# A change to a kernel

A Trainium2 kernel in Tile for eight cores. Each change is traced through the code before it is run; then its result is given, and at the end why.

## The inputs

From the reference program:

~~~python
D_MODEL = 1024
BATCH = 1
SEQ = 1024
DEPTH = 1
A_WIDTH = 256
A_GROUPS = 4
A_GDIM = A_WIDTH // A_GROUPS
CHUNK = 128
B_WIDTH = 256
POOL_WINDOWS = (2, 4, 8, 16)
B_GROUPS = len(POOL_WINDOWS)
B_GDIM = B_WIDTH // B_GROUPS
C_HEADS = 4
C_HEAD_DIM = 64
C_VDIM = 2 * C_HEAD_DIM
C_QK_WIDTH = C_HEADS * 2 * C_HEAD_DIM
C_V_WIDTH = C_HEADS * C_VDIM
Q_BLOCK = 128
N_BUCKETS = 32
MAX_EXACT = 16
MAX_DISTANCE = 128
IN_COLS = 2 * A_WIDTH + B_WIDTH + 2 * C_QK_WIDTH + C_V_WIDTH
N_BRANCH = 3
D_FF = 2816
CONV_WIDTH = 3
EPS = 1e-6
kernel_name = 'hybrid_gated_parallel_block'
_drawn_inputs = setup_float32
def setup_float32(seed: int = 0) -> dict:
    key = jax.random.key(0)
    ks = jax.random.split(key, 24)
    L, D = DEPTH, D_MODEL
    def nrm(k, shape, scale):
        return jax.random.normal(k, shape, jnp.float32) * scale
    def gain(k, shape):
        return 1.0 + nrm(k, shape, 0.05)
    return {
        'x': nrm(ks[0], (BATCH, SEQ, D), 1.0),
        'attn_norm_g': gain(ks[1], (L, D)),
        'w_in': nrm(ks[2], (L, D, IN_COLS), D ** -0.5),
        'w_gate': nrm(ks[3], (L, D, N_BRANCH * D), D ** -0.5),
        'b_gate': nrm(ks[4], (L, N_BRANCH * D), 0.01),
        'sgu_ln_g': gain(ks[5], (L, A_WIDTH)),
        'sgu_ln_b': nrm(ks[6], (L, A_WIDTH), 0.01),
        'sgu_w': nrm(ks[7], (L, A_GROUPS, CHUNK, CHUNK), CHUNK ** -0.5),
        'sgu_b': gain(ks[8], (L, A_GROUPS, CHUNK)),
        'proj_a': nrm(ks[9], (L, A_WIDTH, D), A_WIDTH ** -0.5),
        'pool_w': nrm(ks[10], (L, B_GROUPS, B_GDIM, B_GDIM), B_GDIM ** -0.5),
        'pool_scale': gain(ks[11], (L, B_WIDTH)),
        'proj_b': nrm(ks[12], (L, B_WIDTH, D), B_WIDTH ** -0.5),
        'diff_lam': nrm(ks[13], (L, 4, C_HEAD_DIM), 0.1),
        'diff_subln_g': gain(ks[14], (L, C_VDIM)),
        'proj_c': nrm(ks[15], (L, C_V_WIDTH, D), C_V_WIDTH ** -0.5),
        'w_out': nrm(ks[16], (L, D, D), D ** -0.5),
        'ffn_norm_g': gain(ks[17], (L, D)),
        'w_up': nrm(ks[18], (L, D, 2 * D_FF), D ** -0.5),
        'conv_w': nrm(ks[19], (L, CONV_WIDTH, D_FF), CONV_WIDTH ** -0.5),
        'conv_b': nrm(ks[20], (L, D_FF), 0.01),
        'w_down': nrm(ks[21], (L, D_FF, D), D_FF ** -0.5),
        'rel_bias': nrm(ks[22], (N_BUCKETS, C_HEADS), 0.5),
        'final_norm_g': gain(ks[23], (D,)),
    }
def setup_float32(seed=0):
    import zlib
    import numpy as np
    out = dict(_drawn_inputs(seed))
    spreads = {}
    factors = {'b_gate': 8.0,
     'sgu_ln_g': 4.987,
     'sgu_ln_b': 59.285,
     'sgu_b': 3.891,
     'pool_scale': 2.778,
     'diff_lam': 8.0,
     'diff_subln_g': 2.968,
     'conv_b': 24.651,
     'ffn_norm_g': 3.481}
    for name, (base, spread) in spreads.items():
        noise = np.random.default_rng([zlib.crc32(name.encode()), seed]).standard_normal(out[name].shape)
        drawn = base * np.exp(spread * noise) if base else spread * noise
        out[name] = jnp.asarray(drawn.astype(out[name].dtype))
    for name, factor in factors.items():
        out[name] = (out[name] * factor).astype(out[name].dtype)
    return out
def setup_inputs():
    return {k: jnp.asarray(v).astype(jnp.bfloat16) for k, v in setup_float32(0).items()}
~~~

## The kernel

This version passes the check below. Parts that the changes do not touch are left out, as marked.

~~~python
import math
import ml_dtypes
import numpy as np
import concourse.bass as bass
from concourse import mybir
from concourse.kernels.custom_comms.operand import DstId, remote_transfer
from concourse.libnrt import PhysicalAddress, logical_to_physical_core_id
from concourse.replica_groups import get_dma_mask_from_physical
BF = mybir.dt.bfloat16
F32 = mybir.dt.float32
ACT = mybir.ActivationFunctionType
ALU = mybir.AluOpType
AX = mybir.AxisListType
GROUP = [list(range(8))]
NBF = ml_dtypes.bfloat16
# ... lines 16 to 23 stand in the diff
        "conv_b": (None, "hbm"),
    }
def _bucket(r):
    n = max(r, 0)
    if n < 16:
        return n
    v = 16 + int(np.float32(np.log(np.float32(n) / np.float32(16))) / np.float32(math.log(8.0)) * np.float32(16))
    return min(v, 31)
def _consts():
    cb = np.zeros((128, 448), np.float32)
    cb[:, 0:128] = np.eye(128)
    for r in range(128):
        cb[63 - r % 64, 128 + r] = 1.0
    cb[:, 256:384] = np.triu(np.ones((128, 128)))
    for r in range(128):
        cb[r, 384 + r % 64] = 1.0
    oh = np.zeros((2, 33, 512), np.float32)
    for j in range(2):
        for side in range(2):
            for b in range(2):
                delta = 0 if side == 0 else 64 * (2 * j - 1)
                for n in range(127):
                    r = 128 * (1 - b) + delta + 63 - n
                    col = (side * 2 + b) * 128 + n
                    if r < 0:
                        oh[j, 32, col] = 1.0
                    else:
                        oh[j, _bucket(r), col] += 1.0
                        oh[j, 31, col] -= 1.0
    pc = np.zeros((8, 128, 40), np.float32)
    wins = (2, 4, 8, 16)
    for c in range(8):
        for p in range(128):
            for blk in range(2):
                w = wins[2 * blk + p // 64]
                for t in range(16):
                    pc[c, p, blk * 16 + t] = w / min(t + 1, w) if c == 0 else 1.0
                pc[c, p, 37 + blk] = 1.0 / w
            pc[c, p, 32] = 0.0 if c == 0 else 1.0
            odd = c % 2 == 1
            pc[c, p, 33] = 1.0 if odd else 0.0
            pc[c, p, 34] = 1.0 if (not odd and c > 0) else 0.0
            pc[c, p, 35] = 1.0 if (odd and c > 1) else 0.0
            pc[c, p, 36] = 0.0 if odd else 1.0
            pc[c, p, 39] = 0.125
    return cb.astype(NBF), oh.astype(NBF), pc
def _peer(arm, r):
    return logical_to_physical_core_id(arm.logical - arm.logical % 8 + r, arm.node_id_4)
def _mask(arm, a, b):
    return get_dma_mask_from_physical(_peer(arm, a), _peer(arm, b))
def _bits(m):
    return bin(m).count("1")
def kernel(tc, ins, outs):
    nc = tc.nc
    out = outs[0]
    V, S, G, T = nc.vector, nc.scalar, nc.gpsimd, nc.tensor
    cb_np, oh_np, pc_np = _consts()
    cb_d = nc.inline_tensor(cb_np)
    oh_d = nc.inline_tensor(oh_np)
    pc_d = nc.inline_tensor(pc_np)
    pid = nc.partition_id()
    def send(cc, arm, r, dst_rank, src, dst):
        me = arm.logical % 8
        pa = PhysicalAddress.from_phys(_peer(arm, dst_rank))
        m = _mask(arm, me, dst_rank)
        return remote_transfer(dst_ids=[DstId(rid=pa.rid, pnc=pa.pnc)], dma_engine_mask=m, remote_sem=r.sem, src=src, dst=dst)
    def a2a(dst, src):
        with tc.collective(replica_groups=GROUP, shared_outs=[dst[:]], sems=1, alternate_barrier_sems=True) as cc:
            (r,) = cc.sems
            inc = cc.remote_dma_broadcast_einops(dst[:], src[:], remote_sem=r, rearrange="R p S f -> S p R f")
            cc.wait_inc(r, inc, acquire=[dst[:]])
    def pair(dst, src):
        with tc.collective(replica_groups=GROUP, shared_outs=[dst[:]], sems=1, alternate_barrier_sems=True) as cc:
            (r,) = cc.sems
            for arm in tc.SwitchCoreId([mybir.EngineType.Pool], n=128):
                me = arm.logical % 8
                cc.remote_dma_fused([send(cc, arm, r, me ^ 1, src[:], dst[:])])
# ... lines 101 to 115 stand in the diff
        tc.sbuf_pool(name="wt", bufs=1) as wt,
        tc.sbuf_pool(name="sb", bufs=1) as sb,
        tc.sbuf_pool(name="sb2", bufs=2) as sb2,
# ... lines 119 to 132 stand in the diff
        tri = cb[:, 256:384]
        e2 = cb[:, 384:448]
        mhalf = sb.tile([128, 8], F32, name="mhalf")
        warm = sb.tile([128, 1], F32, name="warm")
        ones = sb.tile([1, 128], BF, name="ones")
        V.memset(mhalf[:], -0.5)
        V.memset(warm[:], 1.0)
        V.memset(ones[:], 1.0)
        G.tensor_tensor(warm[:], warm[:], mhalf[:, 0:1], op=ALU.pow)
        wab = [wt.tile([128, 4, 768], BF, name=f"wab{i}") for i in range(2)]
        w_in = ins["w_in"][0].rearrange("(k p) n -> p k n", p=128)
# ... lines 144 to 213 stand in the diff
            rr = sb.tile([rows, 1], F32, name=f"rr_{name}")
            S.activation(junk[0:rows, :], x_ap, ACT.Square, scale=1.0 / 32.0, accum_out=ss[:])
            G.tensor_scalar(ss[:], ss[:], eps, None, op0=ALU.add)
            G.tensor_tensor(rr[:], ss[:], mhalf[0:rows, 0:1], op=ALU.pow)
            return rr
# ... lines 219 to 255 stand in the diff
                V.tensor_copy(hkt[:, 2 * q : 2 * q + 2, :].rearrange("p k (r t) -> p k r t", r=8), hav[:, :, 2 * q : 2 * q + 2, :].rearrange("p r k t -> p k r t"))
            pps = mt([128, 61], BF)
            T.transpose(pps[:], prB[0:61, :], cb[0:61, 0:61])
            pT = sb.tile([128, 61], F32, name="pT")
            V.tensor_copy(pT[:], pps[:])
            fgn, bgt, psc = pT[:, 0:8], pT[:, 8:14], pT[:, 14:16]
            cw, cbias = pT[:, 17:50], pT[:, 50:61]
            hbg = sb.tile([128, 6], F32, name="hbg")
            V.tensor_scalar(hbg[:], bgt, 0.5, None, op0=ALU.mult)
            sg = sb.tile([128, 1], F32, name="sg")
            V.tensor_scalar(sg[:], pT[:, 16:17], 0.8, None, op0=ALU.mult)
            rvp = mt([1, 512])
            T.matmul(rvp[:], lhsT=relb[:], rhs=oh[:], start=True, stop=True)
            rvs = sb.tile([1, 512], BF, name="rvs")
            V.tensor_copy(rvs[:], rvp[:])
            rvd = dr.tile([1, 512], BF, name="rvd")
            nc.gpsimd.dma_start(rvd[:], rvs[:])
            hank = sb.tile([64, 4, 64], BF, name="hank")
            rvap = rvd[:]
            nc.gpsimd.dma_start(hank[:], bass.AP(tensor=rvap.tensor, offset=rvap.offset, ap=[[1, 64], [128, 4], [1, 64]]))
            def wabk(k, a, b):
                return wab[k // 4][:, k % 4, a:b]
# ... lines 278 to 289 stand in the diff
            mv = sb.tile([128, 2], F32, name="mv")
            V.bn_stats(st[:], vg[:])
            V.bn_aggr(mv[:], st[:])
            vr = sb.tile([128, 1], F32, name="vr")
            G.tensor_scalar(vr[:], mv[:, 1:2], 1e-5, None, op0=ALU.add)
            G.tensor_tensor(vr[:], vr[:], mhalf[:, 0:1], op=ALU.pow)
            V.tensor_scalar(vg[:], vg[:], mv[:, 0:1], vr[:, 0:1], op0=ALU.subtract, op1=ALU.mult)
# ... lines 297 to 327 stand in the diff
            wsT = sb.tile([128, 4, 128], BF, name="wsT")
            V.tensor_tensor(wsT[:], wsp[:], tri.unsqueeze(1).broadcast_to([128, 4, 128]), op=ALU.mult)
            mp = mt([128, 4, 128])
            T.matmul(mp[:].rearrange("p g t -> p (g t)"), lhsT=ones[:], rhs=bs[:], start=True, stop=False)
            for g in range(4):
                T.matmul(mp[:, g, :], lhsT=vn[:, 128 * (g // 2) : 128 * (g // 2) + 128], rhs=wsT[:, g, :], start=False, stop=g == 3)
            yaT = sb.tile([128, 2, 128], BF, name="yaT")
            mpv = mp[:].rearrange("p (b g) t -> p b g t", g=2)
            for g in range(2):
                p0, p1 = 64 * g, 64 * g + 64
                V.tensor_tensor(yaT[p0:p1], uT[p0:p1], mpv[p0:p1, :, g, :], op=ALU.mult)
            kvo = ea.tile([128, 1024], BF, name="kvo")
            kvp = ea.tile([128, 1024], BF, name="kvp")
            kp = mt([128, 512])
            for k in range(8):
                T.matmul(kp[:], lhsT=wqkv[:, 1, k, :], rhs=hav[:, :, k, :], start=k == 0, stop=k == 7)
            V.tensor_copy(kvo[:, 0:512], kp[:])
            vvp = mt([128, 4, 128])
            for m in range(4):
# ... lines 347 to 353 stand in the diff
            qbd = ea.tile([128, 8, 128], BF, name="qbd", tag="h_sb")
            V.memset(qbd[0:64, :, 64:128], 0.0)
            V.memset(qbd[64:128, :, 0:64], 0.0)
# ... lines 357 to 362 stand in the diff
            lsum = sb.tile([128, 2], F32, name="lsum")
            V.tensor_reduce(lsum[:], lpr[:], axis=AX.X, op=ALU.add)
            lexp = sb.tile([128, 2], F32, name="lexp")
            S.activation(lexp[:], lsum[:], ACT.Exp)
            cvec = sb.tile([128, 1], F32, name="cvec")
            V.memset(cvec[:], 1.0)
            V.tensor_scalar(cvec[64:128, :], lexp[64:128, 1:2], lexp[64:128, 0:1], 0.2, op0=ALU.subtract, op1=ALU.subtract)
            ysend = ea.tile([128, 8, 64], BF, name="ysend")
            yc = ea.tile([128, 8, 64], BF, name="yc")
# ... lines 372 to 386 stand in the diff
                    T.matmul(sp[:, side, 0:n], lhsT=qbd[:, i, :], rhs=kvs[side][:, 0:n], start=True, stop=False)
                    if i == 0:
# ... lines 389 to 463 stand in the diff
            for n in range(2):
                for k in range(8):
                    T.matmul(xo[:, n, :], lhsT=mg[:, k, :], rhs=wo[k // 2][:, k % 2, 512 * n : 512 * n + 512], start=k == 0, stop=k == 7)
                V.scalar_tensor_tensor(x1[:, 512 * n : 512 * n + 512], xo[:, n, :], 0.5, x_sb[:, 512 * n : 512 * n + 512], op0=ALU.mult, op1=ALU.add)
            r2 = rms(x1[:], 128, "f", 1024)
            h2 = sb.tile([128, 1024], BF, name="h2")
            V.tensor_scalar(h2[:], x1[:], r2[:, 0:1], None, op0=ALU.mult)
            tp2 = mt([128, 8, 128], BF)
            for k in range(8):
                T.transpose(tp2[:, k, :], h2[:, 128 * k : 128 * k + 128], ident)
            hO = sb.tile([128, 8, 128], BF, name="hO")
            hP = sb.tile([128, 8, 128], BF, name="hP")
            V.tensor_tensor(hO[:], tp2[:], fgn.unsqueeze(2).broadcast_to([128, 8, 128]), op=ALU.mult)
# ... lines 477 to 480 left out
            with tc.collective(replica_groups=GROUP, shared_outs=[hP[:], rec[:]], sems=1, alternate_barrier_sems=True) as cc:
                (r,) = cc.sems
                for arm in tc.SwitchCoreId([mybir.EngineType.Pool], n=128):
                    me = arm.logical % 8
                    tr = [send(cc, arm, r, me ^ 1, hO[:], hP[:])]
                    if me % 2 == 1:
                        for d in (me + 1, me + 2):
                            if d < 8:
                                tr.append(send(cc, arm, r, d, hl[:], rec[:]))
                    n = _bits(_mask(arm, me ^ 1, me))
                    if me >= 2:
                        n += _bits(_mask(arm, me - 1 if me % 2 == 0 else me - 2, me))
                    for t_ in tr:
                        cc.remote_dma_fused([t_])
                    cc.wait_inc(r, n, acquire=[hP[:], rec[:]])
        with tc.tile_pool(name="la", bufs=1, reuse_waits="tile") as la:
# ... lines 497 to 500 left out
            V.tensor_scalar(th[:, 0], hP[:, :, 126:128], pc[:, 33:34], None, op0=ALU.mult)
            V.scalar_tensor_tensor(hx[:, :, 0:2], rec[:], pc[:, 34:35], th[:, 0], op0=ALU.mult, op1=ALU.add)
            V.tensor_scalar(th[:, 1], hO[:, :, 126:128], pc[:, 36:37], None, op0=ALU.mult)
            V.scalar_tensor_tensor(hx[:, :, 130:132], rec[:], pc[:, 35:36], th[:, 1], op0=ALU.mult, op1=ALU.add)
            gu = la.tile([128, 11, 2, 128], BF, name="gu")
            with (
                tc.tile_pool(name="psA", bufs=1, space=bass.MemoryType.PSUM, reuse_waits="tile") as psA,
                tc.tile_pool(name="psG", bufs=2, space=bass.MemoryType.PSUM, reuse_waits="tile") as psG,
            ):
                dacc = [[psA.tile([128, 512], F32, name=f"da{b}{n}") for n in range(2)] for b in range(2)]
                def down(f, blk, n):
                    gi = min(f // 2, 4)
                    T.matmul(dacc[blk][n][:], lhsT=gu[:, f, blk, :], rhs=wdn[gi][:, f - 2 * gi, 512 * n : 512 * n + 512], start=f == 0, stop=f == 10)
                for f in range(11):
                    gi = min(f // 2, 4)
                    fo = 128 * (f - 2 * gi)
                    gp = psG.tile([128, 260], F32, name="gp")
                    uq = psG.tile([128, 2, 128], F32, name="uq")
                    for k in range(8):
                        T.matmul(gp[:], lhsT=wup[gi][0][:, k, fo : fo + 128], rhs=hx[:, k, :], start=k == 0, stop=k == 7)
                    for k in range(8):
                        T.matmul(uq[:], lhsT=wup[gi][1][:, k, fo : fo + 128], rhs=hx[:, k, :].rearrange("p (b t) -> p b t", b=2)[:, :, 2:130], start=k == 0, stop=k == 7)
                    gv = gp[:].rearrange("p (b t) -> p b t", b=2)
                    cv = sb2.tile([128, 2, 128], F32, name="cv")
                    S.activation(cv[:], gv[:, :, 2:130], ACT.Identity, scale=cw[:, 22 + f : 23 + f], bias=cbias[:, f : f + 1])
                    V.scalar_tensor_tensor(cv[:], gv[:, :, 1:129], cw[:, 11 + f : 12 + f], cv[:], op0=ALU.mult, op1=ALU.add)
                    V.scalar_tensor_tensor(cv[:], gv[:, :, 0:128], cw[:, f : f + 1], cv[:], op0=ALU.mult, op1=ALU.add)
                    ge = sb2.tile([128, 2, 128], F32, name="ge")
                    S.activation(ge[:], cv[:], ACT.Gelu)
                    V.tensor_tensor(gu[:, f], uq[:], ge[:], op=ALU.mult)
# ... lines 531 to 538 left out
                S.activation(part[:, 512:1024], dacc[1][1][:], ACT.Copy)
                pair(prec, part)
# ... lines 541 to 543 left out
                V.tensor_tensor(x1[:], x1[:], prec[:], op=ALU.add)
                y = la.tile([128, 1024], F32, name="y")
                for n in range(2):
                    sl = slice(512 * n, 512 * n + 512)
# ... lines 548 to 553 left out
            with tc.collective(replica_groups=GROUP, shared_outs=[gat[:]], sems=1, alternate_barrier_sems=True) as cc:
                (r,) = cc.sems
                for arm in tc.SwitchCoreId([mybir.EngineType.Pool], n=128):
                    me = arm.logical % 8
                    if me == 0:
                        tot = sum(_bits(_mask(arm, s, 0)) for s in range(1, 8))
                        cc.wait_entry_barrier(synchronizes=[gat[:]])
                        cc.wait_inc(r, tot, acquire=[gat[:]])
# ... lines 562 to 566 left out
~~~

## The check

Each version is built for the chip and then run in the instruction-level simulator with its race detector on. The run must end, and the outputs must be finite and agree with the reference within bounds. A version can fail by a data race, a semaphore race, a deadlock, NaN or inf, wrong values, a read of memory that it has not written, or a refusal by the build. The simulator fills memory that was never written with NaN and refuses most reads of bytes that still belong to an earlier tile. Tile gives a tile its slot at its first write; tiles of one tag take their slots in the order in which the code first writes them, while other ready work may be reordered; a deadlock over slots is found when the kernel is built. The race detector takes semaphore waits and drains, with what follows from them, as order. Queue order serves between TensorE's matmuls and transposes, except in the row-tile case below; on another engine it does not order a compute instruction's write after an earlier compute instruction's read, whatever the distance. It also counts as data races, when nothing orders them, two engines on one PSUM bank and 32-partition quadrant, reads included; two matmuls from different row tiles of one tiling mode into one bank and quadrant; and two Pool instructions in which different Q7 cores both read or both write the same 16 partitions, the cores being counted from each operand's start partition. A wait on an engine's compute instruction covers its earlier compute instructions. Most reads of SBUF or PSUM bytes last written under another tensor's name are refused, padding included.

## Change 1, to the kernel above

~~~diff
--- before.py
+++ after.py
@@ -16,8 +16,7 @@
 NEG = -1e30
 def input_shard_spec():
     return {
-        "w_gate": (None, None, ("core_a", "core_b")),
-        "b_gate": (None, ("core_a", "core_b")),
+        "x": (None, ("core_a", "core_b", "hbm"), None),
         "rel_bias": (None, ("core_a", "core_b")),
         "w_down": (None, "hbm", None),
         "conv_w": (None, None, "hbm"),
@@ -101,15 +100,20 @@
                 n = _bits(_mask(arm, me, me ^ 1))
             cc.wait_inc(r, n, acquire=[dst[:]])
     loads = []
-    def load(dst, src, gate=3):
-        i = nc.sync.dma_start(dst, src)
-        if len(loads) >= gate:
+    def after(i, *deps):
+        for d in deps:
             tc.add_manual_dep(
                 i.ins,
-                loads[-gate].ins.name,
+                d.ins.name,
                 mybir.DependencyInfo(mybir.DependencyClass.Sync, mybir.DependencyReason.DATA),
                 reason="load pacing",
             )
+    def load(dst, src, gate=2, dep=None):
+        i = nc.sync.dma_start(dst, src)
+        if dep is not None:
+            after(i, dep)
+        if len(loads) >= gate:
+            after(i, loads[-gate])
         loads.append(i)
         return i
     with (
@@ -119,14 +123,12 @@
         tc.tile_pool(name="dr", bufs=1, space=bass.MemoryType.DRAM) as dr,
     ):
         x_sb = sb.tile([128, 1024], BF, name="x_sb")
-        xh_sb = sb.tile([16, 1024], BF, name="xh_sb")
         cb = sb.tile([128, 448], BF, name="cb")
         prA = sb.tile([8, 128], BF, name="prA")
         prB = sb.tile([72, 128], BF, name="prB")
         pc = sb.tile([128, 40], F32, name="pc")
-        nc.sync.dma_start(x_sb[:], ins["x"][0, bass.ds(pid * 128, 128), :])
+        nc.sync.dma_start(x_sb[:], ins["x"][0])
         nc.scalar.dma_start(cb[:], cb_d[:])
-        nc.sync.dma_start(xh_sb[:], ins["x"][0, bass.ds(((pid + 7) % 8) * 128 + 112, 16), :])
         nc.scalar.dma_start(prA[:], ins["attn_norm_g"].rearrange("o (k p) -> (o k) p", p=128))
         ident = cb[:, 0:128]
         jmat = cb[0:64, 128:256]
@@ -144,70 +146,77 @@
         for i in range(2):
             load(wab[i][:], w_in[:, 4 * i : 4 * i + 4, 0:768])
         wqkv = wt.tile([128, 3, 8, 128], BF, name="wqkv")
-        for i in (1, 2, 0):
-            load(wqkv[:, i, :, :], w_in[:, :, bass.ds((pid // 2) * 128 + (768 + 512 * i), 128)])
-        nc.gpsimd.dma_start(pc[:], pc_d[bass.ds(pid, 1), :, :].rearrange("o p f -> (o p) f"))
+        head = pid // 2
+        def load_qkv(i, **kw):
+            load(wqkv[:, i, :, :], w_in[:, :, bass.ds(head * 128 + (768 + 512 * i), 128)], **kw)
+        load_qkv(1)
+        load_qkv(2)
         sguw = sb.tile([128, 4, 128], BF, name="sguw")
-        nc.gpsimd.dma_start(sguw[:], ins["sgu_w"][0].rearrange("g t s -> t g s"))
+        nc.scalar.dma_start(sguw[:], ins["sgu_w"][0].rearrange("g t s -> t g s"))
         lng = sb.tile([128, 256], BF, name="lng")
         lnb = sb.tile([128, 256], BF, name="lnb")
-        nc.gpsimd.dma_start(lng[:], ins["sgu_ln_g"][0:1, :].partition_broadcast(128))
-        nc.gpsimd.dma_start(lnb[:], ins["sgu_ln_b"][0:1, :].partition_broadcast(128))
+        nc.scalar.dma_start(lng[:], ins["sgu_ln_g"][0:1, :].partition_broadcast(128))
+        nc.scalar.dma_start(lnb[:], ins["sgu_ln_b"][0:1, :].partition_broadcast(128))
         bs = sb.tile([1, 512], BF, name="bs")
-        nc.gpsimd.dma_start(bs[:], ins["sgu_b"].rearrange("o g t -> o (g t)"))
+        nc.scalar.dma_start(bs[:], ins["sgu_b"].rearrange("o g t -> o (g t)"))
+        nc.sync.dma_start(pc[:], pc_d[bass.ds(pid, 1), :, :].rearrange("o p f -> (o p) f"))
         pwd = sb.tile([128, 2, 128], BF, name="pwd")
         V.memset(pwd[:], 0.0)
-        for g in range(4):
-            q = 64 * (g % 2)
-            nc.gpsimd.dma_start(pwd[q : q + 64, g // 2, q : q + 64], ins["pool_w"][0, g])
+        pwv = ins["pool_w"][0].rearrange("(b g) c d -> g c b d", g=2)
+        for g in range(2):
+            q = 64 * g
+            nc.sync.dma_start(pwd[q : q + 64, :, q : q + 64], pwv[g])
+        nc.sync.dma_start(prB[0:8, :], ins["ffn_norm_g"].rearrange("o (k p) -> (o k) p", p=128))
+        bgv = ins["b_gate"].rearrange("o (k p) -> (o k) p", p=128)
+        for br in range(3):
+            nc.sync.dma_start(prB[8 + 2 * br : 10 + 2 * br, :], bgv[bass.ds(head * 2 + 8 * br, 2), :])
+        nc.sync.dma_start(prB[14:16, :], ins["pool_scale"].rearrange("o (k p) -> (o k) p", p=128))
+        nc.sync.dma_start(prB[16:17, :], ins["diff_subln_g"][:, :])
+        nc.sync.dma_start(prB[17:50, :], ins["conv_w"].rearrange("o w (f p) -> (o w f) p", p=128))
+        nc.sync.dma_start(prB[50:61, :], ins["conv_b"].rearrange("o (f p) -> (o f) p", p=128))
         relb = sb.tile([33, 1], BF, name="relb")
         V.memset(relb[:], NEG)
-        nc.gpsimd.dma_start(relb[0:32, :], ins["rel_bias"][:, :])
+        nc.sync.dma_start(relb[0:32, :], ins["rel_bias"][:, :])
         oh = sb.tile([33, 512], BF, name="oh")
-        nc.gpsimd.dma_start(oh[:], oh_d[bass.ds(pid % 2, 1), :, :].rearrange("o p f -> (o p) f"))
+        nc.sync.dma_start(oh[:], oh_d[bass.ds(pid % 2, 1), :, :].rearrange("o p f -> (o p) f"))
         dl = sb.tile([128, 256], BF, name="dl")
-        nc.gpsimd.dma_start(dl[:], ins["diff_lam"].rearrange("o a d -> o (a d)").partition_broadcast(128))
-        nc.gpsimd.dma_start(prB[0:8, :], ins["ffn_norm_g"].rearrange("o (k p) -> (o k) p", p=128))
-        nc.gpsimd.dma_start(prB[8:14, :], ins["b_gate"].rearrange("o (k p) -> (o k) p", p=128))
-        nc.gpsimd.dma_start(prB[14:16, :], ins["pool_scale"].rearrange("o (k p) -> (o k) p", p=128))
-        nc.gpsimd.dma_start(prB[16:17, :], ins["diff_subln_g"][:, :])
-        nc.gpsimd.dma_start(prB[17:50, :], ins["conv_w"].rearrange("o w (f p) -> (o w f) p", p=128))
-        nc.gpsimd.dma_start(prB[50:61, :], ins["conv_b"].rearrange("o (f p) -> (o f) p", p=128))
-        fg = sb.tile([128, 1024], BF, name="fg")
-        nc.gpsimd.dma_start(fg[:], ins["final_norm_g"].rearrange("(o d) -> o d", o=1).partition_broadcast(128))
+        nc.sync.dma_start(dl[:], ins["diff_lam"].rearrange("o a d -> o (a d)").partition_broadcast(128))
         wg = [wt.tile([128, 8, 256], BF, name=f"wg{i}") for i in range(3)]
-        wgv = ins["w_gate"][0].rearrange("(k p) n -> p k n", p=128)
-        for i in range(3):
-            load(wg[i][:], wgv[:, :, 256 * i : 256 * i + 256])
         pall = wt.tile([128, 8, 1024], BF, name="pall")
         pa, pb, pcw = pall[:, 0:2, :], pall[:, 2:4, :], pall[:, 4:8, :]
-        load(pa, ins["proj_a"][0].rearrange("(k p) n -> p k n", p=128))
-        load(pb, ins["proj_b"][0].rearrange("(k p) n -> p k n", p=128))
-        pcv = ins["proj_c"][0].rearrange("(k p) n -> p k n", p=128)
-        for i in range(2):
-            load(pcw[:, 2 * i : 2 * i + 2, :], pcv[:, 2 * i : 2 * i + 2, :])
         wo = [wt.tile([128, 2, 1024], BF, name=f"wo{i}") for i in range(4)]
-        wov = ins["w_out"][0].rearrange("(k p) n -> p k n", p=128)
-        for i in range(4):
-            load(wo[i][:], wov[:, 2 * i : 2 * i + 2, :])
-        wupv = ins["w_up"][0].rearrange("(k p) n -> p k n", p=128)
+        fg = sb.tile([128, 1024], BF, name="fg")
+        par = pid % 2
         wup = []
         wdn = []
-        wdv = ins["w_down"][0].rearrange("(f p) n -> p f n", p=128)
-        par = pid % 2
         fgroups = [(0, 2), (2, 2), (4, 2), (6, 2), (8, 3)]
-        wd_groups = [(0, 2), (2, 2), (4, 2), (6, 2), (8, 3)]
-        for gi, (f0, nf) in enumerate(fgroups):
-            pairt = []
-            for half in range(2):
-                tag = {2: ("wg0", "wg1"), 4: ("wab0", "wab1")}.get(gi, (f"wup{gi}_0", f"wup{gi}_1"))[half]
-                w = wt.tile([128, 8, 128 * nf], BF, name=f"wup{gi}_{half}", tag=tag)
-                load(w[:], wupv[:, :, bass.ds(par * 1408 + (2816 * half + 128 * f0), 128 * nf)])
-                pairt.append(w)
-            wup.append(pairt)
-            wd = wt.tile([128, nf, 1024], BF, name=f"wdn{gi}")
-            load(wd[:], wdv[:, f0 : f0 + nf, :])
-            wdn.append(wd)
+        def load_rest(dep):
+            load_qkv(0, dep=dep)
+            wgv = ins["w_gate"][0].rearrange("(k p) n -> p k n", p=128)
+            for i in range(3):
+                load(wg[i][:], wgv[:, :, bass.ds(head * 256 + 1024 * i, 256)])
+            load(pa, ins["proj_a"][0].rearrange("(k p) n -> p k n", p=128))
+            load(pb, ins["proj_b"][0].rearrange("(k p) n -> p k n", p=128))
+            pcv = ins["proj_c"][0].rearrange("(k p) n -> p k n", p=128)
+            for i in range(2):
+                load(pcw[:, 2 * i : 2 * i + 2, :], pcv[:, 2 * i : 2 * i + 2, :])
+            wov = ins["w_out"][0].rearrange("(k p) n -> p k n", p=128)
+            for i in range(4):
+                load(wo[i][:], wov[:, 2 * i : 2 * i + 2, :])
+            wupv = ins["w_up"][0].rearrange("(k p) n -> p k n", p=128)
+            wdv = ins["w_down"][0].rearrange("(f p) n -> p f n", p=128)
+            for gi, (f0, nf) in enumerate(fgroups):
+                pairt = []
+                for half in range(2):
+                    tag = {2: ("wg0", "wg1"), 4: ("wab0", "wab1")}.get(gi, (f"wup{gi}_0", f"wup{gi}_1"))[half]
+                    w = wt.tile([128, 8, 128 * nf], BF, name=f"wup{gi}_{half}", tag=tag)
+                    load(w[:], wupv[:, :, bass.ds(par * 1408 + (2816 * half + 128 * f0), 128 * nf)])
+                    pairt.append(w)
+                wup.append(pairt)
+                wd = wt.tile([128, nf, 1024], BF, name=f"wdn{gi}")
+                load(wd[:], wdv[:, f0 : f0 + nf, :])
+                wdn.append(wd)
+            nc.sync.dma_start(fg[:], ins["final_norm_g"].rearrange("(o d) -> o d", o=1).partition_broadcast(128))
         def rms(x_ap, rows, name, n_out, eps=1e-6):
             junk = sb.tile([128, 1024], BF, name="junk", tag="junk")
             ss = sb.tile([rows, 1], F32, name=f"ss_{name}")
@@ -219,37 +228,38 @@
         with (
             tc.sbuf_pool(name="ea", bufs=1) as ea,
             tc.psum_pool(name="psS", bufs=2) as psS,
-            tc.psum_pool(name="psM", bufs=4) as psM,
+            tc.psum_pool(name="psM", bufs=3) as psM,
+            tc.psum_pool(name="psG", bufs=1) as psGt,
         ):
             def mt(shape, dt=F32):
                 return psM.tile(shape, dt, name="m", tag="m")
+            def gt(shape, dt=F32):
+                return psGt.tile(shape, dt, name="g", tag="g")
             gps = mt([128, 8], BF)
             T.transpose(gps[:], prA[:], cb[0:8, 0:8])
             ag = sb.tile([128, 8], F32, name="ag")
             V.tensor_copy(ag[:], gps[:])
             h_sb = ea.tile([128, 1024], BF, name="h_sb")
-            hh_sb = ea.tile([16, 1024], BF, name="hh_sb")
             rr = rms(x_sb[:], 128, "a", 1024)
             V.tensor_scalar(h_sb[:], x_sb[:], rr[:, 0:1], None, op0=ALU.mult)
-            rh = rms(xh_sb[:], 16, "h", 1024)
-            V.tensor_scalar(hh_sb[:], xh_sb[:], rh[:, 0:1], None, op0=ALU.mult)
-            hT = sb.tile([128, 8, 144], BF, name="hT")
-            tp = mt([128, 8, 128], BF)
-            for k in range(8):
-                T.transpose(tp[:, k, :], h_sb[:, 128 * k : 128 * k + 128], ident)
-            V.tensor_tensor(hT[:, :, 16:144], tp[:], ag[:].unsqueeze(2).broadcast_to([128, 8, 128]), op=ALU.mult)
-            tph = mt([128, 8, 16], BF)
-            for k in range(8):
-                T.transpose(tph[:, k, :], hh_sb[:, 128 * k : 128 * k + 128], cb[0:16, 0:16])
-            V.tensor_tensor(hT[:, :, 0:16], tph[:], ag[:].unsqueeze(2).broadcast_to([128, 8, 16]), op=ALU.mult)
+            hT = sb.tile([128, 8, 128], BF, name="hT")
             hsend = ea.tile([128, 8, 512], BF, name="hsend")
             hall = ea.tile([128, 8, 512], BF, name="hall")
+            hsv = hsend[:].rearrange("p s (k t) -> p s k t", k=8)
+            for q in range(2):
+                ks = slice(4 * q, 4 * q + 4)
+                tp = mt([128, 4, 128], BF)
+                for k in range(4):
+                    T.transpose(tp[:, k, :], h_sb[:, 512 * q + 128 * k : 512 * q + 128 * k + 128], ident)
+                V.tensor_tensor(hT[:, ks, :], tp[:], ag[:, ks].unsqueeze(2).broadcast_to([128, 4, 128]), op=ALU.mult)
             for s in range(8):
                 j = s % 2
-                o = hsend[:, s, :].rearrange("p (k t) -> p k t", k=8)
-                i_ = hT[:, :, 16 + 64 * j : 80 + 64 * j]
-                V.tensor_copy(o, i_)
+                if s < 5:
+                    cp = V.tensor_copy(hsv[:, s], hT[:, :, 64 * j : 64 * j + 64])
+                else:
+                    S.activation(hsv[:, s], hT[:, :, 64 * j : 64 * j + 64], ACT.Copy)
             a2a(hall, hsend)
+            load_rest(cp)
             hav = hall[:].rearrange("p r (k t) -> p r k t", k=8)
             hkt = ea.tile([128, 8, 512], BF, name="hkt")
             for q in range(4):
@@ -278,12 +288,12 @@
             up = mt([128, 2, 128])
             for b in range(2):
                 for k in range(8):
-                    T.matmul(up[:, b, :], lhsT=wabk(k, 128 * b, 128 * b + 128), rhs=hT[:, k, 16:144], start=k == 0, stop=k == 7)
+                    T.matmul(up[:, b, :], lhsT=wabk(k, 128 * b, 128 * b + 128), rhs=hT[:, k, :], start=k == 0, stop=k == 7)
             uT = ea.tile([128, 2, 128], BF, name="uT")
             S.activation(uT[:], up[:], ACT.Gelu)
             vp = mt([128, 256])
             for k in range(8):
-                T.matmul(vp[:], lhsT=hT[:, k, 16:144], rhs=wabk(k, 256, 512), start=k == 0, stop=k == 7)
+                T.matmul(vp[:], lhsT=hT[:, k, :], rhs=wabk(k, 256, 512), start=k == 0, stop=k == 7)
             vg = ea.tile([128, 256], F32, name="vg")
             S.activation(vg[:], vp[:], ACT.Gelu)
             st = sb.tile([128, 6], F32, name="st")
@@ -297,31 +307,16 @@
             V.tensor_tensor(vg[:], vg[:], lng[:], op=ALU.mult)
             vn = ea.tile([128, 256], BF, name="vn")
             V.tensor_tensor(vn[:], vg[:], lnb[:], op=ALU.add)
-            zp = mt([128, 2, 144])
+            zp = mt([128, 2, 128])
             for b in range(2):
                 for k in range(8):
                     T.matmul(zp[:, b, :], lhsT=wabk(k, 512 + 128 * b, 640 + 128 * b), rhs=hT[:, k, :], start=k == 0, stop=k == 7)
             zb = ea.tile([128, 2, 144], F32, name="zb")
-            S.activation(zb[:], zp[:], ACT.Copy)
-            V.tensor_scalar(zb[:, :, 0:16], zb[:, :, 0:16], pc[:, 32:33], None, op0=ALU.mult)
-            s2 = ea.tile([128, 2, 144], F32, name="s2")
-            s4 = ea.tile([128, 2, 144], F32, name="s4")
-            s8 = ea.tile([128, 144], F32, name="s8")
-            s16 = ea.tile([128, 144], F32, name="s16")
-            V.tensor_tensor(s2[:, :, 1:144], zb[:, :, 1:144], zb[:, :, 0:143], op=ALU.add)
-            V.tensor_tensor(s4[:, :, 3:144], s2[:, :, 3:144], s2[:, :, 1:142], op=ALU.add)
-            V.tensor_tensor(s8[:, 7:144], s4[:, 1, 7:144], s4[:, 1, 3:140], op=ALU.add)
-            V.tensor_tensor(s16[64:128, 15:144], s8[64:128, 15:144], s8[64:128, 7:136], op=ALU.add)
-            pTm = ea.tile([128, 2, 128], BF, name="pTm")
-            for (ap, blk, p0) in ((s2[0:64, 0], 0, 0), (s4[64:128, 0], 0, 64), (s8[0:64], 1, 0), (s16[64:128], 1, 64)):
-                p1 = p0 + 64
-                V.tensor_tensor(ap[:, 16:32], ap[:, 16:32], pc[p0:p1, 16 * blk : 16 * blk + 16], op=ALU.mult)
-                V.scalar_tensor_tensor(pTm[p0:p1, blk, :], ap[:, 16:144], pc[p0:p1, 37 + blk : 38 + blk], zb[p0:p1, blk, 16:144], op0=ALU.mult, op1=ALU.subtract)
-            ybp = mt([128, 2, 128])
-            ybT = sb.tile([128, 2, 128], BF, name="ybT")
-            for b in range(2):
-                T.matmul(ybp[:, b, :], lhsT=pwd[:, b, :], rhs=pTm[:, b, :], start=True, stop=True)
-                V.tensor_scalar(ybT[:, b, :], ybp[:, b, :], psc[:, b : b + 1], None, op0=ALU.mult)
+            zl = ea.tile([128, 2, 16], F32, name="zl")
+            zr = ea.tile([128, 2, 16], F32, name="zr")
+            S.activation(zb[:, :, 16:144], zp[:], ACT.Copy)
+            V.tensor_copy(zl[:], zb[:, :, 128:144])
+            V.memset(zr[:], 0.0)
             wsp = mt([128, 4, 128], BF)
             for g in range(4):
                 T.transpose(wsp[:, g, :], sguw[:, g, :], ident)
@@ -347,7 +342,17 @@
                 for k in range(8):
                     T.matmul(vvp[:, m, :], lhsT=hkt[:, k, 128 * m : 128 * m + 128], rhs=wqkv[:, 2, k, :], start=k == 0, stop=k == 7)
             S.activation(kvo[:, 512:1024], vvp[:].rearrange("p m d -> p (m d)"), ACT.Copy)
-            pair(kvp, kvo)
+            with tc.collective(replica_groups=GROUP, shared_outs=[kvp[:], zr[:]], sems=1, alternate_barrier_sems=True) as cc:
+                (r,) = cc.sems
+                for arm in tc.SwitchCoreId([mybir.EngineType.Pool], n=128):
+                    me = arm.logical % 8
+                    cc.remote_dma_fused([send(cc, arm, r, me ^ 1, kvo[:], kvp[:])])
+                    n = _bits(_mask(arm, me ^ 1, me))
+                    if me < 7:
+                        cc.remote_dma_fused([send(cc, arm, r, me + 1, zl[:], zr[:])])
+                    if me > 0:
+                        n += _bits(_mask(arm, me - 1, me))
+                    cc.wait_inc(r, n, acquire=[kvp[:], zr[:]])
             qp = mt([128, 512])
             for k in range(8):
                 T.matmul(qp[:], lhsT=wqkv[:, 0, k, :], rhs=hkt[:, k, :], start=k == 0, stop=k == 7)
@@ -357,6 +362,25 @@
             for c in range(2):
                 p0, p1 = 64 * c, 64 * c + 64
                 V.tensor_scalar(qbd[p0:p1, :, p0:p1], qp[p0:p1, :].rearrange("p (b t) -> p b t", b=8), 0.125, None, op0=ALU.mult)
+            V.tensor_copy(zb[:, :, 0:16], zr[:])
+            s2 = ea.tile([128, 2, 144], F32, name="s2")
+            s4 = ea.tile([128, 2, 144], F32, name="s4")
+            s8 = ea.tile([128, 144], F32, name="s8")
+            s16 = ea.tile([128, 144], F32, name="s16")
+            V.tensor_tensor(s2[:, :, 1:144], zb[:, :, 1:144], zb[:, :, 0:143], op=ALU.add)
+            V.tensor_tensor(s4[:, :, 3:144], s2[:, :, 3:144], s2[:, :, 1:142], op=ALU.add)
+            V.tensor_tensor(s8[:, 7:144], s4[:, 1, 7:144], s4[:, 1, 3:140], op=ALU.add)
+            V.tensor_tensor(s16[64:128, 15:144], s8[64:128, 15:144], s8[64:128, 7:136], op=ALU.add)
+            pTm = ea.tile([128, 2, 128], BF, name="pTm")
+            for (ap, blk, p0) in ((s2[0:64, 0], 0, 0), (s4[64:128, 0], 0, 64), (s8[0:64], 1, 0), (s16[64:128], 1, 64)):
+                p1 = p0 + 64
+                V.tensor_tensor(ap[:, 16:32], ap[:, 16:32], pc[p0:p1, 16 * blk : 16 * blk + 16], op=ALU.mult)
+                V.scalar_tensor_tensor(pTm[p0:p1, blk, :], ap[:, 16:144], pc[p0:p1, 37 + blk : 38 + blk], zb[p0:p1, blk, 16:144], op0=ALU.mult, op1=ALU.subtract)
+            ybp = gt([128, 2, 128])
+            ybT = sb.tile([128, 2, 128], BF, name="ybT")
+            for b in range(2):
+                T.matmul(ybp[:, b, :], lhsT=pwd[:, b, :], rhs=pTm[:, b, :], start=True, stop=True)
+                V.tensor_scalar(ybT[:, b, :], ybp[:, b, :], psc[:, b : b + 1], None, op0=ALU.mult)
             dlv = dl[:].rearrange("p (a b d) -> p a b d", a=2, b=2)
             lpr = sb.tile([128, 2, 64], F32, name="lpr")
             V.tensor_tensor(lpr[:], dlv[:, :, 0, :], dlv[:, :, 1, :], op=ALU.mult)
@@ -372,15 +396,43 @@
             ss8 = sb.tile([64, 8], F32, name="ss8")
             r8 = sb.tile([64, 8], F32, name="r8")
             kvs = (kvo, kvp)
-            gsend = ea.tile([128, 8, 384], BF, name="gsend", tag="hsend")
-            tg = ea.tile([128, 8, 384], BF, name="tg", tag="hall")
-            gsv = gsend[:].rearrange("p s (i t) -> p s i t", i=6)
+            gsab = ea.tile([128, 8, 256], BF, name="gsab")
+            gsc = ea.tile([128, 8, 128], BF, name="gsc")
+            tgab = ea.tile([128, 8, 256], BF, name="tgab")
+            tgcc = ea.tile([128, 8, 128], BF, name="tgcc")
+            tgc = ea.tile([128, 3, 8, 128], BF, name="tgc")
             def gates(i):
-                gp = mt([128, 512])
+                br, b = divmod(i, 2)
+                gp = gt([128, 512])
                 for k in range(8):
-                    T.matmul(gp[:], lhsT=wg[i // 2][:, k, 128 * (i % 2) : 128 * (i % 2) + 128], rhs=hkt[:, k, :], start=k == 0, stop=k == 7)
-                S.activation(gsv[:, :, i, :], gp[:].rearrange("p (s t) -> p s t", s=8), ACT.Tanh, bias=hbg[:, i : i + 1], scale=0.5)
-            def attend(i, ob):
+                    T.matmul(gp[:], lhsT=wg[br][:, k, 128 * b : 128 * b + 128], rhs=hkt[:, k, :], start=k == 0, stop=k == 7)
+                dst = gsab[:, :, 64 * i : 64 * i + 64] if br < 2 else gsc[:, :, 64 * b : 64 * b + 64]
+                S.activation(dst, gp[:].rearrange("p (s t) -> p s t", s=8), ACT.Tanh, bias=hbg[:, i : i + 1], scale=0.5)
+            def unpack(src, br, off):
+                for b in range(2):
+                    o = tgc[:, br].rearrange("p (h b) (j t) -> p b h j t", b=2, j=2)[:, b]
+                    V.tensor_copy(o, src[:, :, off + 64 * b : off + 64 * b + 64].rearrange("p (h j) t -> p h j t", j=2))
+            acc = ea.tile([128, 8, 128], F32, name="acc")
+            mg = ea.tile([128, 8, 128], BF, name="mg")
+            def project(alloc, q, w, y, nk):
+                pp = alloc([128, 4, 128])
+                for b in range(4):
+                    blk = 4 * q + b
+                    for k in range(nk):
+                        T.matmul(pp[:, b, :], lhsT=w[:, k, 128 * blk : 128 * blk + 128], rhs=y(k), start=k == 0, stop=k == nk - 1)
+                return pp
+            def gated_ab():
+                for q in range(2):
+                    qs = slice(4 * q, 4 * q + 4)
+                    pp = project(gt, q, pa, lambda k: yaT[:, k, :], 2)
+                    V.scalar_tensor_tensor(acc[:, qs], tgc[:, 0, qs], 1.0, pp[:], op0=ALU.add, op1=ALU.mult)
+                    pp = project(gt, q, pb, lambda k: ybT[:, k, :], 2)
+                    tmp = sb2.tile([128, 4, 128], F32, name="gtmp")
+                    V.scalar_tensor_tensor(tmp[:], tgc[:, 1, qs], 1.0, pp[:], op0=ALU.add, op1=ALU.mult)
+                    G.tensor_tensor(acc[:, qs], acc[:, qs], tmp[:], op=ALU.add)
+            sps, Ps, aTs, rss = {}, {}, {}, {}
+            osb = ea.tile([64, 8, 128], F32, name="osb")
+            def att_a(i):
                 n = 64 * (i + 1)
                 sp = psS.tile([128, 2, 512], F32, name="sp", tag="sp")
                 for side in range(2):
@@ -389,75 +441,92 @@
                         T.matmul(sp[:, side, 0:64], lhsT=jmat, rhs=hank[:, 2 * side + 1, :], start=False, stop=True)
                     else:
                         T.matmul(sp[:, side, n - 128 : n], lhsT=jmat, rhs=hank[:, 2 * side : 2 * side + 2, :], start=False, stop=True)
-                nm = sb2.tile([128, 1], F32, name="nm")
+                nm = sb2.tile([128, 1], F32, name="nm", bufs=3)
                 V.tensor_reduce(nm[:], sp[:, :, 0:n], axis=AX.XY, op=ALU.max, negate=True)
-                P = sb2.tile([128, 2, 512], BF, name="P")
+                P = sb2.tile([128, 2, 512], BF, name="P", bufs=3)
                 if i % 2 == 0:
                     G.memset(P[:, :, n : n + 64], 0.0)
-                rs = sb2.tile([128, 1], F32, name="rs")
+                rs = sb2.tile([128, 1], F32, name="rs", bufs=3)
                 S.activation(P[:, :, 0:n], sp[:, :, 0:n], ACT.Exp, bias=nm[:, 0:1], accum_out=rs[:])
-                ri = sb2.tile([128, 1], F32, name="ri")
+                ri = sb2.tile([128, 1], F32, name="ri", bufs=3)
                 V.reciprocal(ri[:], rs[:])
-                C = sb2.tile([128, 64], BF, name="C")
+                C = sb2.tile([128, 64], BF, name="C", bufs=3)
                 V.tensor_scalar(C[:], e2, ri[:, 0:1], cvec[:, 0:1], op0=ALU.mult, op1=ALU.mult)
+                Ps[i] = (P, C)
+            def att_b(i):
+                P, C = Ps[i]
                 m_n = (i + 2) // 2
                 at = mt([128, 8, 64])
                 for side in range(2):
                     for m in range(m_n):
                         T.matmul(at[:, side * m_n + m, :], lhsT=P[:, side, 128 * m : 128 * m + 128], rhs=C[:], start=True, stop=True)
-                aT = sb2.tile([128, 8, 64], BF, name="aT")
-                V.tensor_copy(aT[:, 0:m_n, :], at[:, 0:m_n, :])
-                S.activation(aT[:, m_n : 2 * m_n, :], at[:, m_n : 2 * m_n, :], ACT.Copy)
+                aT = sb2.tile([128, 8, 64], BF, name="aT", bufs=3)
+                V.tensor_copy(aT[:, 0 : 2 * m_n, :], at[:, 0 : 2 * m_n, :])
+                aTs[i] = aT
+            def att_c(i):
+                aT = aTs[i]
+                m_n = (i + 2) // 2
+                ob = mt([64, 128])
                 for idx in range(2 * m_n):
                     side, m = divmod(idx, m_n)
-                    T.matmul(ob[:, i % 4, :], lhsT=aT[:, idx, :], rhs=kvs[side][:, 512 + 128 * m : 640 + 128 * m], start=idx == 0, stop=idx == 2 * m_n - 1)
+                    T.matmul(ob[:], lhsT=aT[:, idx, :], rhs=kvs[side][:, 512 + 128 * m : 640 + 128 * m], start=idx == 0, stop=idx == 2 * m_n - 1)
+                S.activation(osb[:, i, :], ob[:], ACT.Copy)
                 junk = sb2.tile([64, 128], F32, name="junk2")
-                S.activation(junk[:], ob[:, i % 4, :], ACT.Square, scale=1.0 / math.sqrt(128.0), accum_out=ss8[:, i : i + 1])
-            def finish_half(hf, ob):
-                sl = slice(4 * hf, 4 * hf + 4)
+                S.activation(junk[:], ob[:], ACT.Square, scale=1.0 / math.sqrt(128.0), accum_out=ss8[:, i : i + 1])
+            def finish(lo, hi):
+                nn = hi - lo
+                sl = slice(lo, hi)
                 G.tensor_scalar(r8[:, sl], ss8[:, sl], 1e-5, None, op0=ALU.add)
-                G.tensor_tensor(r8[:, sl], r8[:, sl], mhalf[0:64, 0:4], op=ALU.pow)
+                G.tensor_tensor(r8[:, sl], r8[:, sl], mhalf[0:64, 0:nn], op=ALU.pow)
                 on = sb2.tile([64, 4, 128], BF, name="on")
-                V.tensor_tensor(on[:], ob[:], r8[:, sl].unsqueeze(2).broadcast_to([64, 4, 128]), op=ALU.mult)
+                V.tensor_tensor(on[:, 0:nn], osb[:, sl], r8[:, sl].unsqueeze(2).broadcast_to([64, nn, 128]), op=ALU.mult)
                 ot = mt([128, 4, 64], BF)
-                for i in range(4):
+                for i in range(nn):
                     T.transpose(ot[:, i, :], on[:, i, :], cb[0:64, 0:64])
-                V.tensor_scalar(ysend[:, sl, :], ot[:], sg[:, 0:1], None, op0=ALU.mult)
-            for hf in (1, 0):
-                ob = mt([64, 4, 128])
-                for i in (3, 2, 1, 0):
-                    attend(4 * hf + i, ob)
-                finish_half(hf, ob)
+                V.tensor_scalar(ysend[:, sl, :], ot[:, 0:nn, :], sg[:, 0:1], None, op0=ALU.mult)
+            att_a(7)
+            att_a(6)
+            att_b(7)
+            att_a(5)
+            att_c(7)
+            att_b(6)
+            att_a(4)
+            att_c(6)
+            att_b(5)
+            att_a(3)
+            att_c(5)
+            att_b(4)
+            att_a(2)
+            att_c(4)
+            att_b(3)
+            finish(4, 8)
+            att_a(1)
+            att_c(3)
+            att_b(2)
+            att_a(0)
+            att_c(2)
+            att_b(1)
+            finish(2, 4)
+            att_c(1)
+            att_b(0)
+            att_c(0)
+            finish(0, 2)
+            for i in range(4):
+                gates(i)
+            a2a(tgab, gsab)
             a2a(yc, ysend)
-            for i in range(6):
-                gates(i)
-            a2a(tg, gsend)
-            tgv = tg[:].rearrange("p (h j) (i t) -> p h j i t", h=4, i=6)
-            tgc = ea.tile([128, 24, 128], BF, name="tgc")
-            for h in range(4):
-                V.tensor_copy(tgc[:, 6 * h : 6 * h + 6, :].rearrange("p i (j t) -> p i j t", j=2), tgv[:, h].rearrange("p j i t -> p i j t"))
-            acc = ea.tile([128, 8, 128], BF, name="acc")
-            mg = ea.tile([128, 8, 128], BF, name="mg", tag="hh_sb")
-            def project(branch, q, w, y, nk):
-                pp = mt([128, 4, 128])
-                for b in range(4):
-                    blk = 4 * q + b
-                    for k in range(nk):
-                        T.matmul(pp[:, b, :], lhsT=w[:, k, 128 * blk : 128 * blk + 128], rhs=y(k), start=k == 0, stop=k == nk - 1)
-                return pp
+            unpack(tgab, 0, 0)
+            unpack(tgab, 1, 128)
+            gates(4)
+            gates(5)
+            a2a(tgcc, gsc)
+            gated_ab()
+            unpack(tgcc, 2, 0)
             for q in range(2):
                 qs = slice(4 * q, 4 * q + 4)
-                pp = project(0, q, pa, lambda k: yaT[:, k, :], 2)
-                V.scalar_tensor_tensor(acc[:, qs], tgc[:, 4 * q : 4 * q + 4], 1.0, pp[:], op0=ALU.add, op1=ALU.mult)
-                pp = project(1, q, pb, lambda k: ybT[:, k, :], 2)
+                pp = project(mt, q, pcw, lambda k: yc[:, 2 * k : 2 * k + 2, :], 4)
                 tmp = sb2.tile([128, 4, 128], F32, name="gtmp")
-                V.scalar_tensor_tensor(tmp[:], tgc[:, 8 + 4 * q : 12 + 4 * q], 1.0, pp[:], op0=ALU.add, op1=ALU.mult)
-                G.tensor_tensor(acc[:, qs], acc[:, qs], tmp[:], op=ALU.add)
-            for q in range(2):
-                qs = slice(4 * q, 4 * q + 4)
-                pp = project(2, q, pcw, lambda k: yc[:, 2 * k : 2 * k + 2, :], 4)
-                tmp = sb2.tile([128, 4, 128], F32, name="gtmp")
-                V.scalar_tensor_tensor(tmp[:], tgc[:, 16 + 4 * q : 20 + 4 * q], 1.0, pp[:], op0=ALU.add, op1=ALU.mult)
+                V.scalar_tensor_tensor(tmp[:], tgc[:, 2, qs], 1.0, pp[:], op0=ALU.add, op1=ALU.mult)
                 V.tensor_tensor(mg[:, qs], acc[:, qs], tmp[:], op=ALU.add)
             x1 = sb.tile([128, 1024], F32, name="x1")
             xo = psS.tile([128, 2, 512], F32, name="sp", tag="sp")
~~~

### Trace

1. The hunks in order.
 - Shard spec: `w_gate` and `b_gate` become whole, `x` is cut eight ways.
 - `load`: gate 3 to 2, new helper `after` and argument `dep`.
 - `xh_sb` goes; `x_sb` loads `ins["x"][0]`.
 - Small loads move from the Pool queue to SP and ACT; `load_rest(dep)` holds the later weights.
 - PSUM: `psM` 4 to 3 slots, new pool `psG` with one, helper `gt`.
 - `hT` shrinks to `[128, 8, 128]`, `hh_sb` goes, `hsend` is filled by V and S.
 - `zp` shrinks; `zl` and `zr` appear, and `zr` joins the `kvp` collective.
 - Pooling moves after `qbd`.
 - Gates: `gsab`, `gsc`, `tgab`, `tgcc` replace `gsend` and `tg`; `tgc` is reshaped; `mg` loses its tag.
 - Attention splits into `att_a/b/c` and `finish`; `osb` is new, with `bufs=3` on `nm, P, rs, ri, C, aT`.

2. Is the `x` shard the 128 rows of this core? `rel_bias` on `("core_a", "core_b")` gives one column per head, `relb` being `[33, 1]`, so those axes make pid // 2. `conv_w` on `"hbm"` gives 1408 columns, matching `par * 1408`, so that axis is pid % 2. Together they index pid, as the old `pid * 128` did. Closed.

3. Do gate columns and biases agree? `wgv[:, :, bass.ds(head * 256 + 1024 * i, 256)]` takes branch i, blocks 2·head and 2·head+1. The bias rows are `head * 2 + 8 * br`, two each, into prB rows 8–13, and 1024/128 = 8. `hbg` column i = 2·br + b. In `unpack`, source rank 2h + j and half b land in `tgc[:, br]` block 2h + b, tokens 64j onward; rank 7 gives h = 3, j = 1, so blocks 6 and 7. The values match. The prB rows written are 0–7, 8–13, 14–15, 16, 17–49 and 50–60, all 61 that the transpose reads.

4. Can the halo counts disagree? Core 0 waits for the bits of 1→0. Core 3 waits for 2→3 twice, and core 2 sends it `kvo` and `zl`. Core 4 waits for 5→4 and 3→4. Core 7 waits for 6→7 twice, and sends no `zl` because of `if me < 7`. Every wait equals what is sent. Core 0 reads `zr` from `V.memset(zr[:], 0.0)`; elsewhere the remote write lands in a buffer named in `shared_outs`, and `acquire=[kvp[:], zr[:]]` orders `V.tensor_copy(zb[:, :, 0:16], zr[:])` after it. `zl` holds zb columns 128–143, tokens 112–127, the right halo. `s2` column 0 is unwritten, but `s4` starts at `s2[:, :, 1:142]`, so it is not read.

5. PSUM: `sp` takes 2 banks × 2 slots = 4, `psM` 3, `psG` 1, in all 8 banks, which is what the Trainium skill's PSUM page gives per partition. Each `mt` and `gt` tile is at most 2 KiB, one bank.

6. Slot cycles? Each `gt` tile (ybp, gates 0–3, gates 4–5, then four in `gated_ab`) is drained by the V or S line directly after it. `P` has three slots: P7, P6, P5, then P4 takes P7's after `att_b(7)`, which stands earlier. `wup2` takes the tags `wg0` and `wg1`, so its load on SP waits for gates 0–3. Behind it on SP are `wdn2`, the later groups and `fg`, none of which gates 0–3 read. The pacing dependencies point only to earlier loads, and `dep` to the V copy of s = 4, which reads only `hT`. No cycle is found.

7. Attention coverage. i = 7: n = 512, m_n = 4. i = 6: n = 448, and columns 448–511 are zeroed by the memset. i = 0: n = 64, m_n = 1, columns 64–127 zeroed. `finish(4, 8)` follows `att_c(4)`, `finish(2, 4)` follows `att_c(2)`, and `finish(0, 2)` follows `att_c(0)`; all ss8 and osb columns exist by then. Pool touches only SBUF in the new lines.

8. SBUF growth is large: does the total fit? Bytes per partition, `wt` first: wab 2 × 6144 (wup4 shares), wqkv 6144, wg 3 × 4096 (wup2 shares two), pall 16384, wo 16384, wup 6 × 4096 = 24576, wdn 4 × 4096 + 6144 = 22528. Sum 110592.

9. `ea` after the change: h_sb/qbd 2048; hsend, hall, hkt 3 × 8192; uT 512, vg 1024, vn 512; zb 1152, zl and zr 256; s2 and s4 2304, s8 and s16 1152, pTm 512; kvo and kvp 4096; ysend and yc 2048; gsab 4096, gsc 2048, tgab 4096, tgcc 2048; tgc 6144; acc 4096; mg 2048; osb 4096. Sum 68864, against 50176 before. The increase is 12288 for the gate buffers, which used to ride on tags `hsend` and `hall`, 4096 for osb, 2048 for acc, now F32, and 256 for the halo.

10. `sb2`: P 6144, C 384, aT 3072, nm/rs/ri 288, junk2 1024, on 2048, gtmp 4096, cv and ge 4096. Sum 21152, before about 17856. These pools are open together: `sb2` and `wt` outlive `ea`.

11. `sb`: x_sb 2048, cb 896, prA and prB 512, pc 160, ones 256, sguw 1024, lng and lnb 1024, bs 1024, pwd 512, oh 1024, dl 512, fg 2048, junk 2048, hT 2048, pT 256, rvs 1024, hank 512, wsT 1024, yaT and ybT 1024, lpr 512, x1 4096, h2, hO, hP 6144, and small tiles about 650. Sum about 30380.

12. Total: 110592 + 68864 + 21152 + 30380 = about 230990. The Trainium skill's SBUF page gives 224 KiB = 229376 active per partition and about 208 KiB = 212992 usable. The total is about 1600 bytes above even the active size. The same sum for the passing version gives about 211370, some 1600 below 208 KiB. What could still save the new version is that the usable limit there lies above 208 KiB, or that the allocator packs tighter than this sum. The first reading still leaves the new total over the memory; only the second could save it, and no printed line shows tiles of different tags sharing bytes.

13. Forecast. Dataflow, counts, banks and orderings close in steps 2–7; the riskiest new access there is the remote write to `zr`, closed by `acquire=[kvp[:], zr[:]]`. The one finding is space: about 19.6 KB more per partition, which takes the sum past the memory itself. It would be met at build, before anything runs, so a refusal for lack of SBUF is the expected first failure, with tighter packing than the sum as the remaining doubt.

Verdict before the run: the build refuses it (chance of passing: 36 in 100).

### Result

The version was refused by the build.

~~~text
ValueError: Not enough space for pool "ea" with 67.25 kb per partition, max_allocated=0 in MemoryType.SB. There was 49.46875 kb per partition left
Pool allocated at kernel.py:264
~~~

## Trying a fix

Steps 9 and 12 found this. The message's 67.25 kb is step 9's 68864 bytes for `ea`; the 49.46875 kb left are 50656, so 18208 must go. Tags on dead slots supply that and keep the split gates, `osb` and three-deep buffers.

~~~diff
--- before.py
+++ after.py
@@ -397,8 +397,8 @@
             r8 = sb.tile([64, 8], F32, name="r8")
             kvs = (kvo, kvp)
-            gsab = ea.tile([128, 8, 256], BF, name="gsab")
-            gsc = ea.tile([128, 8, 128], BF, name="gsc")
-            tgab = ea.tile([128, 8, 256], BF, name="tgab")
-            tgcc = ea.tile([128, 8, 128], BF, name="tgcc")
+            gsab = ea.tile([128, 8, 256], BF, name="gsab", tag="hsend")
+            gsc = ea.tile([128, 8, 128], BF, name="gsc", tag="h_sb")
+            tgab = ea.tile([128, 8, 256], BF, name="tgab", tag="hall")
+            tgcc = ea.tile([128, 8, 128], BF, name="tgcc", tag="kvp")
             tgc = ea.tile([128, 3, 8, 128], BF, name="tgc")
             def gates(i):
@@ -413,6 +413,6 @@
                     o = tgc[:, br].rearrange("p (h b) (j t) -> p b h j t", b=2, j=2)[:, b]
                     V.tensor_copy(o, src[:, :, off + 64 * b : off + 64 * b + 64].rearrange("p (h j) t -> p h j t", j=2))
-            acc = ea.tile([128, 8, 128], F32, name="acc")
-            mg = ea.tile([128, 8, 128], BF, name="mg")
+            acc = ea.tile([128, 8, 128], F32, name="acc", tag="osb")
+            mg = ea.tile([128, 8, 128], BF, name="mg", tag="hkt")
             def project(alloc, q, w, y, nk):
                 pp = alloc([128, 4, 128])
~~~

The tags save 4096 each for `gsab`, `tgab` and `acc`, 2048 each for `gsc`, `tgcc` and `mg`: 18432. `ea` becomes 50432, 224 bytes under the room left. Each new tile is first written after the last use of the old one in the code, so no slot cycle is expected. The new risk is the remote write of `tgcc` over `kvp`, as `tg` once shared `hall`. A fault that the refusal hid, in the halo collective or scheduling, weighs more. Chance of passing: 64 in 100.

The patched version passed the check.

The run confirms that `ea`, at 50432 bytes by the forecast's count, now fits, and that `tgcc` over `kvp` raises no race; the patched version was not run on a chip. The patch cures the fault. It gives up overlap: the writes of gates 4 and 5 into `gsc` now wait for the reads of `qbd`, and those of `acc` for the reads of `osb`. The margin is 224 bytes; `ysend` on the dead `vg` would save 1024 more. No tag was tested alone.

## Why change 1 failed

The rule, from the message with the language's tag slots: an open pool reserves the sum over its tags, each its largest tile times its number of slots, and it must fit in what the other open pools leave. Before the change `tag="hsend"` on `gsend`, `tag="hall"` on `tg` and `tag="hh_sb"` on `mg` kept `ea` small. The untagged gate buffers add 12288 bytes to it, `osb` 4096, `acc`, now F32, 2048, and `zl` and `zr` 256; `mg` adds nothing, since it takes the 2048 that `hh_sb` gave up. `bufs=3` on `P`, `aT`, `C`, `nm`, `rs` and `ri` also took 3296 from what is left for it.

On a chip. The build refuses this version, so no program exists and nothing reaches a chip.

The trace in hindsight. Steps 8 to 12 decided it, and the cause is the real one. Step 12's doubt, that "the allocator packs tighter than this sum", is settled for `ea`, which was charged in full. Its other reading, a limit above 208 KiB, gets no support from the message: steps 8, 10 and 11 give about 162124 for the outer pools, and with the room left that makes about 212780, some 212 below 212992. The passing kernel, summed at about 211370, fits below that. Steps 2 to 7 were not tested by the refused build; the patched version passed with the lines they traced, changed only in tags.

To carry over. When a change adds buffers, gives buffers their own tags that used to share slots, or raises `bufs`, add up each open pool per tag in bytes, and compare the new pool with what the other open pools leave.
